# A change to a kernel

A Trainium2 kernel in raw Bass. Each change is traced through the code before it is run; then its result is given, and at the end why.

## The inputs

From the reference program:

~~~python
D_MODEL = 1024
BATCH = 1
SEQ = 256
DEPTH = 2
CHUNK = 64
PLE_DIM = 256
EPS = 1e-6
N_EVEN = (DEPTH + 1) // 2
N_ODD = DEPTH // 2
MIX_WIDTH = D_MODEL
A_HEADS = 8
A_HEAD_DIM = MIX_WIDTH // 2 // A_HEADS
A_WIDTH = A_HEADS * A_HEAD_DIM
GMLP_BLOCK = 128
B_WIDTH = MIX_WIDTH - A_WIDTH
CONV_W = 3
AB_IN = 2 * A_WIDTH + 3 * B_WIDTH
C_HEAD_DIM = 128
C_HEADS = D_MODEL // C_HEAD_DIM
C_WIDTH = C_HEADS * C_HEAD_DIM
D_FF = ((8 * D_MODEL // 3 + 127) // 128) * 128
N_EXPERTS = 8
TOP_K = 2
E_FF = 7 * D_MODEL // 2
kernel_name = "hybrid_gmlp_shortconv_hgrn2_moe_trunk"
_drawn_inputs = setup_inputs
def setup_inputs(seed: int = 0) -> dict:
    key = jax.random.key(seed)
    ks = iter(jax.random.split(key, 32))
    f32 = jnp.float32
    def nrm(shape, scale):
        return jax.random.normal(next(ks), shape, f32) * scale
    return {
        "x": nrm((BATCH, SEQ, D_MODEL), 1.0),
        "p": nrm((DEPTH, BATCH, SEQ, PLE_DIM), 1.0),
        "norm_g": 1.0 + nrm((DEPTH, 4, D_MODEL), 0.1),
        "w_in_ab": nrm((N_EVEN, D_MODEL, AB_IN), D_MODEL ** -0.5),
        "a_ln_g": 1.0 + nrm((N_EVEN, A_WIDTH), 0.1),
        "a_ln_b": nrm((N_EVEN, A_WIDTH), 0.1),
        "a_ws": nrm((N_EVEN, A_HEADS, GMLP_BLOCK, GMLP_BLOCK), GMLP_BLOCK ** -0.5),
        "a_bs": 1.0 + nrm((N_EVEN, A_HEADS, GMLP_BLOCK), 0.1),
        "b_conv": nrm((N_EVEN, CONV_W, B_WIDTH), CONV_W ** -0.5),
        "w_out_ab": nrm((N_EVEN, MIX_WIDTH, D_MODEL), MIX_WIDTH ** -0.5),
        "ffn_w_gu": nrm((N_EVEN, D_MODEL, 2 * D_FF), D_MODEL ** -0.5),
        "ffn_w_down": nrm((N_EVEN, D_FF, D_MODEL), D_FF ** -0.5),
        "w_in_c": nrm((N_ODD, D_MODEL, 4 * C_WIDTH), D_MODEL ** -0.5),
        "lb_param": nrm((DEPTH, C_WIDTH), 0.5),
        "c_onorm_g": 1.0 + nrm((N_ODD, C_WIDTH), 0.1),
        "w_out_c": nrm((N_ODD, C_WIDTH, D_MODEL), C_WIDTH ** -0.5),
        "w_router": nrm((N_ODD, D_MODEL, N_EXPERTS), D_MODEL ** -0.5),
        "b_router": nrm((N_ODD, N_EXPERTS), 0.01),
        "e_w_gu": nrm((N_ODD, N_EXPERTS, D_MODEL, 2 * E_FF), D_MODEL ** -0.5),
        "e_w_down": nrm((N_ODD, N_EXPERTS, E_FF, D_MODEL), E_FF ** -0.5),
        "ple_w_proj": nrm((DEPTH, PLE_DIM, D_MODEL), PLE_DIM ** -0.5),
        "ple_w_gate": nrm((DEPTH, D_MODEL, D_MODEL), D_MODEL ** -0.5),
    }
def setup_inputs(seed=0):
    import zlib
    import numpy as np
    out = dict(_drawn_inputs(seed))
    spreads = {}
    factors = {}
    for name, (base, spread) in spreads.items():
        noise = np.random.default_rng([zlib.crc32(name.encode()), seed]).standard_normal(out[name].shape)
        drawn = base * np.exp(spread * noise) if base else spread * noise
        out[name] = __import__('jax').numpy.asarray(drawn.astype(out[name].dtype))
    for name, factor in factors.items():
        out[name] = (out[name] * factor).astype(out[name].dtype)
    return out
~~~

## The kernel

This version passes the check below. Parts that the changes do not touch are left out, as marked.

~~~python
from contextlib import ExitStack
import concourse.bass as bass
from concourse import mybir
ALU = mybir.AluOpType
ACT = mybir.ActivationFunctionType
AXX = mybir.AxisListType.X
F32 = mybir.dt.float32
F32R = mybir.dt.float32r
BF16 = mybir.dt.bfloat16
I32 = mybir.dt.int32
U8 = mybir.dt.uint8
P = 128
# ... lines 13 to 16 left out
N = 512
EPS = 1e-6
V_N00, V_N02, V_N10, V_N12, V_LB0, V_LB1, V_ABS, V_CONV, V_ON, V_COLS = 0, 8, 16, 24, 32, 40, 48, 56, 68, 76
def trunk(nc, x_d, pT_d, columns_d, norm_g, w_in_ab, a_ln_g, a_ln_b, wsT_d, w_out_ab, ffn_w_gu,
          ffn_w_down, w_in_c, c_onorm_g, w_out_c, w_router, b_router, e_w_gu, e_w_down,
          ple_w_proj, ple_w_gate, out_d):
    _, SEQ, D = x_d.shape
    T = SEQ // P
    KT = D // P
    HK = KT // 2
    FF = ffn_w_down.shape[1]
    FB = FF // 256
    E = e_w_down.shape[1]
    EF = e_w_down.shape[2]
    EU = EF // N
    ITEM = 6 * EU
    CAP = 88
    SLOTS = 96
    MAIN = 4 * SLOTS
    XTRA = T * P * 2 // (CAP + 1)
    assert 3 * CAP >= T * P
    ITEMS = E + XTRA
# ... lines 39 to 46 left out
    G_OUTC = G_INC + 16
    G_MOE = G_OUTC + 4
    assert G_MOE % RING == 0 and ITEM % RING == 0 and G_MOE % RAW == 0
    with ExitStack() as ctx:
        def sb(name, shape, dt=F32):
            return ctx.enter_context(nc.sbuf_tensor(name, shape, dt))
        def sem(name):
            return ctx.enter_context(nc.semaphore(name))
# ... lines 55 to 67 left out
        he_last = nc.alloc_sbuf_tensor_at("he_last", [P, MAIN], F32, offset=hT_at)
        he = sb("he", [P, MAIN])
        SC = sb("SC", [P, 9 * 1024 + 8])
        ident = sb("ident", [P, P])
        ident16 = sb("ident16", [P, P], BF16)
        ones = sb("ones", [P, P], BF16)
        before = sb("before", [P, P], BF16)
# ... lines 75 to 77 left out
        zeros = sb("zeros", [P, N], BF16)
# ... lines 79 to 91 left out
        PS = ctx.enter_context(nc.psum_tensor("PS", [P, 8, N], F32))
# ... lines 93 to 115 left out
        selT = junk[:, :].bitcast(F32).rearrange("p (t n) -> p t n", t=T)[:, :, MAIN:N]
# ... lines 117 to 133 left out
        acc = area(0, 2).rearrange("p (t n) -> p t n", t=T)
# ... lines 135 to 154 left out
        ye = raw[:, 0, 0:D]
        moved_at = SC[:, 4 * 1024 + T * P + T * P // 2:4 * 1024 + 2 * T * P]
        sel = SC[:, 4 * 1024:4 * 1024 + T * P].rearrange("p (t c) -> p t c", t=T)
        sel16 = SC[:, 4 * 1024 + T * P:4 * 1024 + T * P + T * P // 2].bitcast(BF16).rearrange("p (t c) -> p t c", t=T)
# ... lines 159 to 161 left out
        hi_done, lo_done, used = sem("hi_done"), sem("lo_done"), sem("used")
# ... lines 163 to 175 left out
        x_ready, y_half = sem("x_ready"), sem("y_half")
# ... lines 177 to 181 left out
        silu_done, h_ready, cur_step = sem("silu_done"), sem("h_ready"), sem("cur_step")
        hT_psum, hT_act, hT_ready = sem("hT_psum"), sem("hT_act"), sem("hT_ready")
        pT_act, pT_ready = sem("pT_act"), sem("pT_ready")
# ... lines 185 to 188 left out
            sem("fT_psum"), sem("fT_act"), sem("k_ready"), sem("qT_psum"), sem("qT_act"))
        qk_ready, at_done, attn_ready, gate_half = sem("qk_ready"), sem("at_done"), sem("attn_ready"), sem("gate_half")
        o_done, o_sq, o_ready = sem("o_done"), sem("o_sq"), sem("o_ready")
        met, fifth_done = sem("met"), sem("fifth_done")
        exp_ask, exp_done = sem("exp_ask"), sem("exp_done")
# ... lines 194 to 199 stand in the diff
        ye_act, sc_done, acc_done = sem("ye_act"), sem("scattered"), sem("acc_done")
        x_stored, src_ready, x_rows, rows_held = sem("x_stored"), sem("src_ready"), sem("x_rows"), sem("rows_held")
        rows_turned, rows_clear = sem("rows_turned"), sem("rows_clear")
        last_landed = sem("last_landed")
        rows_zero, rows_psum, dst_ready, y_evac, rows_written, y_loaded, y_seen = (
            sem("rows_zero"), sem("rows_psum"), sem("dst_ready"), sem("y_evac"), sem("rows_written"), sem("y_loaded"),
# ... lines 206 to 210 left out
        def raw_slot(g):
            return g % RAW if g < G_MOE else g % RING
        def raw_part(g, s):
            k = raw_slot(g)
            return raw[:, k, s * HW:(s + 1) * HW] if k < RAW else more_raw[k - RAW][:, s * HW:(s + 1) * HW]
# ... lines 216 to 226 left out
        Y_OUT, Y_FFN, Y_PLE0, Y_OUTC, Y_MOE, Y_PLE1 = 0, 2, 5, 7, 9, 10
# ... lines 228 to 244 left out
        block = ctx.enter_context(nc.Block())
        @block.sync
        def _(sp):
            def load(g, src, turns=0, first=False):
                back = RAW if g < G_MOE or first else RING
                for s in range(2):
# ... lines 251 to 254 left out
                    sp.dma_start(raw_part(g, s), src[:, part]).then_inc(raw_full[raw_slot(g)][s], 16)
# ... lines 256 to 300 left out
            def unit_gu(g, e, u, turns, first=False):
                for q in range(4):
                    if first and q == RAW:
                        sp.wait_ge(o_ready, T)
                    src = e_w_gu[bass.ds(e, 1), bass.ds(u * 4 + q, 1), :, :]
                    load_whole(g + q, src.rearrange("e g p n -> p (e g n)"), turns, first and q < RAW)
            def unit_down(g, e, u, turns):
                for j in range(2):
                    src = dn[bass.ds(e, 1), bass.ds(u * (N * D) + 2 * j * P * D, 2 * P * D)]
                    load_whole(g + j, src.rearrange("e (p m) -> p (e m)", p=P), turns)
# ... lines 311 to 320 left out
            for j in range(5):
                src = ple_w_gate[4 + j - 1] if j else ple_w_proj[1].rearrange("(p r) n -> p (r n)", p=P)
                sp.wait_ge(used, 2 * (G_MOE - RING + j + 1))
# ... lines 324 to 328 left out
            last_item = sp.value_load(itab[0:1, 0:1], min_val=E - 1, max_val=ITEMS - 1)
# ... lines 330 to 343 left out
        def _(pool):
# ... lines 345 to 356 left out
            pool.memset(zeros[:, :], 0.0).then_inc(consts, 1)
# ... lines 358 to 403 left out
            pool.memset(xg_rows[0:SLOTS, :], 0.0).then_inc(rows_clear, 1)
# ... lines 405 to 426 left out
            last_item = pool.value_load(itab[0:1, 0:1], min_val=E - 1, max_val=ITEMS - 1)
# ... lines 428 to 442 left out
        def _(pe):
# ... lines 444 to 530 left out
            for h in range(AH):
                o = PS[:, 2 + h // 4, (h % 4) * P:(h % 4 + 1) * P].rearrange("p (t d) -> p t d", t=T)
                m = pe.matmul(o, wsT[:, h, :], vc[:, :, h * AD:(h + 1) * AD], start=True, stop=True,
                              skip_group_check=True)
# ... lines 535 to 577 left out
            def ffn_last(g, n):
                pe.wait_ge(hT_ready, n)
                pe.wait_ge(lo_done, 2 * g + 2)
                for t in range(T):
                    for c in range(2):
                        for r in range(2):
                            m = down_part(g, r, c, t, False, r == 1, hT_last)
                            if t == T - 1 and c == 1:
                                m.then_inc(used, 1)
                        if not (t == T - 1 and c == 1):
                            m.then_inc(y_half, 1)
# ... lines 589 to 614 left out
            pe.wait_ge(hT_ready, FB - 1)
# ... lines 616 to 619 left out
            def proj_half(layer, g, kk, turns=0, counts=(1, 1)):
                pe.wait_ge(lo_done, turns * 2 * RING + (2 * g + kk + 1))
                for c in range(2):
                    for t in range(T):
                        a_hi, a_lo = (v[:, kk * T + t, :] for v in pT_split[layer])
                        w = slice(kk * D + c * N, kk * D + (c + 1) * N)
                        m = split_matmul(PS[:, embed_banks[layer][2 * c + t], :], a_hi, a_lo,
                                         w_hi[:, g % RING, w], w_lo[:, g % RING, w], kk == 0, kk == 1)
                if counts[kk]:
                    m.then_inc(used, counts[kk])
# ... lines 630 to 633 left out
            pe.wait_ge(pT_ready, 1)
# ... lines 635 to 643 left out
            def proj_part(n, s):
# ... lines 645 to 648 left out
                m.then_inc(used, 1)
            def proj_quarter(n, s, t):
# ... lines 651 to 654 left out
                if t == T - 1:
                    m.then_inc(used, 1)
# ... lines 657 to 663 left out
            def level(n):
                pe.wait_ge(qk_ready, n + 1)
                for hd in range(HEADS):
                    for t in range(T):
# ... lines 668 to 673 left out
                        elif n == 7:
                            c = (hd % 4 * T + t) * (P // 2)
                            half = slice(t * P, t * P + P // 2)
                            m = pe.matmul(PS[0:P // 2, level_bank(7) + hd // 4, c:c + P // 2], kT[:, hd, half],
                                          qT[:, hd, t * P + P // 2:(t + 1) * P], start=True, stop=True,
                                          skip_group_check=True)
                        elif n == 6:
                            for m_ in range(2):
                                a = m_ * (P // 2)
                                c = (hd % 4 * T + t) * (P // 2) + m_ * 32
                                m = pe.matmul(PS[a:a + 32, level_bank(6) + hd // 4, c:c + 32],
                                              kT[:, hd, t * P + a:t * P + a + 32],
                                              qT[:, hd, t * P + a + 32:t * P + a + 64], start=True, stop=True,
                                              skip_group_check=True)
# ... lines 688 to 734 left out
            def weigh_values(t):
                pe.wait_ge(attn_ready, t + 1)
                for hd in range(HEADS):
                    o = PS[:, o_bank(t) + hd // 4, (hd % 4) * P:(hd % 4 + 1) * P]
                    m = pe.matmul(o, attn[:, hd, t, :], iv[:, t, hd * HD:(hd + 1) * HD], start=True, stop=(t == 0),
                                  skip_group_check=True)
                    if t == 1:
                        m = pe.matmul(o, attx[:, hd, :], iv[:, 0, hd * HD:(hd + 1) * HD], start=False, stop=True,
                                      skip_group_check=True)
# ... lines 744 to 765 left out
            for t in range(T):
# ... lines 767 to 770 left out
                for k in range(KT):
# ... lines 772 to 775 left out
                    m = pe.matmul(PS[:, 0, t * E:(t + 1) * E], x_cols[:, t, k, :], wr[:, k, :],
                                  start=(k == 0), stop=(k == KT - 1), skip_group_check=True)
# ... lines 778 to 781 left out
            pe.matmul(PS[:, 1, 0:E], before[:, :], chosen[:, 0, :], start=True, stop=True, skip_group_check=True)
            pe.matmul(PS[:, 1, E:2 * E], before[:, :], chosen[:, 1, :], start=True, stop=False, skip_group_check=True)
            pe.matmul(PS[:, 1, E:2 * E], ones[:, :], chosen[:, 0, :], start=False, stop=True,
                      skip_group_check=True).then_inc(cnt_done, 1)
            pe.matmul(PS[:, 4, 0:E], ones[:, :], chosen[:, 0, :], start=True, stop=False, skip_group_check=True)
            pe.matmul(PS[:, 4, 0:E], ones[:, :], chosen[:, 1, :], start=False, stop=True,
                      skip_group_check=True).then_inc(total_done, 1)
            def gather(quarter):
                for k in (2 * quarter, 2 * quarter + 1):
                    for t in range(T):
                        m = pe.matmul(PS[:, GATHERED[quarter], (k % 2) * P:(k % 2) * P + CAP], xn[:, t, k * P:(k + 1) * P],
                                      sel[:, t, 0:CAP], start=(t == 0), stop=(t == T - 1), skip_group_check=True)
# ... lines 794 to 800 stand in the diff
                for t in range(T):
                    for a in range(2):
                        for c in range(0, CAP, 32):
                            end = min(c + 32, CAP)
# ... lines 805 to 817 stand in the diff
                paired = w.rearrange("p (j c r) -> p j r c", j=2, r=2)
                for b in range(4):
                    for f in range(4):
                        m = pe.matmul(PS[32 * f:32 * (f + 1), side, b * SLOTS:b * SLOTS + CAP], paired[:, b // 2, b % 2, 32 * f:32 * (f + 1)],
                                      xe[:, k, :], start=(k == 0 and b == 0), stop=(k == KT - 1), skip_group_check=True)
                return m
            def unit_gu(g, turns, sides=(0, 1), quarters=False):
                for side in sides:
                    for k in range(KT):
                        h, j = k // HK, k % HK
                        if quarters and j % 2 == 0:
                            pe.wait_ge((xg_act, xg_ready)[j // 2], h + 1)
                        granule = g + 2 * side + h
                        if j == 0:
                            landed(granule, turns)
                        m = feature_strips(side, k, raw_part(granule, j // 2)[:, j % 2 * N:(j % 2 + 1) * N])
                        if j % 2:
# ... lines 835 to 917 stand in the diff
            for quarter in range(4):
                gather(quarter)
            unit_gu(G_MOE, 0, (0,), True)
# ... lines 921 to 938 stand in the diff
                scatter(1, c)
            turn_x(4, 0, True)
            hold(6, 0)
            for t in range(T):
                for j in range(4):
                    if t == 0 and j == 2:
                        turn_x(4, 1, True)
                    seg(G_MOE + 1 + j, OUT_FINAL + j // 2, j % 2, t, j % 2 == 0, j % 2 == 1, 5 * T, j % 2 == 1)
        @block.scalar
        def _(act):
            def hi(g, turns=0):
                for s in range(2):
                    part = slice(s * HW, (s + 1) * HW)
                    if g >= RING:
                        act.wait_ge(used, turns * 2 * RING + (2 * (g - RING) + s + 1))
                    act.wait_ge(raw_full[raw_slot(g)][s], raw_count(g, turns))
                    act.activation(w_hi[:, g % RING, part], raw_part(g, s), ACT.Copy).then_inc(hi_done, 1)
            def product(g, turns=0):
                act.wait_ge(used, turns * 2 * RING + 2 * g)
# ... lines 958 to 960 left out
            def xT_half(t, n, v, b, final=False):
                act.wait_ge(xT_psum, 2 * T * n + 2 * t + b + 1)
                if v is None:
                    act.activation(xT_hi[:, HK * b:HK * (b + 1), t * P:(t + 1) * P],
                                   PS[:, tile_bank(t, final) + b, :].rearrange("p (k c) -> p k c", k=HK),
                                   ACT.Copy).then_inc(xT_act, 1)
# ... lines 967 to 1018 left out
            act.activation(cT[:, :, 2:SEQ + 2], PS[:, 2:4, :].rearrange("p b (k s) -> p (b k) s", k=2),
                           ACT.Copy).then_inc(cT_ready, 1)
# ... lines 1021 to 1023 left out
            act.activation(xT_hi[:, HK:KT, :], ybT, ACT.Copy).then_inc(yb_act, 1)
# ... lines 1025 to 1028 left out
            act.activation(xT_hi[:, 0:HK, :], PS[:, 0:2, :].rearrange("p b (k s) -> p (b k) s", k=2),
                           ACT.Copy).then_inc(ya_act, 1)
            his(14, 16)
            for c in range(2):
                act.wait_ge(y_half, Y_OUT + c + 1)
# ... lines 1034 to 1043 left out
            def silu(b):
# ... lines 1045 to 1047 left out
                m.then_inc(silu_done, 1)
            def hT(n, b):
                act.wait_ge(hT_psum, n)
                act.activation(hT_hi[:, :], PS[:, b, :], ACT.Copy).then_inc(hT_act, 1)
# ... lines 1052 to 1080 left out
            act.wait_ge(hT_psum, FB)
            act.activation(hT_last[0], PS[:, 0, :].rearrange("p (k c) -> p k c", k=HK), ACT.Copy).then_inc(hT_act, 1)
            def pT(n):
                act.wait_ge(p_full, 16 * n)
                act.activation(pT_split[n - 1][0], pT_in.rearrange("p (k c) -> p k c", c=P), ACT.Copy).then_inc(pT_act, 1)
# ... lines 1086 to 1089 left out
            for c in range(2):
                act.wait_ge(y_half, Y_FFN + c + 1)
                square_psum(0, c)
            act.wait_ge(y_half, Y_FFN + 3)
# ... lines 1094 to 1101 left out
            for t in range(T):
                if t:
                    his(54, 56)
                for c in range(2):
                    if t == 0:
                        act.wait_ge(y_half, Y_PLE0 + c + 1)
# ... lines 1108 to 1156 left out
            act.activation(attn[0:P // 2, :, :, P // 2:P].rearrange("p h t n -> p (h t) n"),
                           PS[0:P // 2, level_bank(7):level_bank(7) + 2, :].rearrange("p b (g n) -> p (b g) n", n=P // 2),
                           ACT.Copy).then_inc(attn_ready, 1)
# ... lines 1160 to 1179 left out
            def x_columns(t):
                act.wait_ge(xT_psum, 2 * T * 5 + 2 * t + 2)
                act.activation(x_cols[:, t, HK:KT, :],
                               PS[:, tile_bank(t, False) + 1, :].rearrange("p (k c) -> p k c", k=HK), ACT.Copy).then_inc(columns_by_act, 1)
            def scale_x(t):
                act.wait_ge(rstd_ready, 3 * T + t + 1)
                act.activation(xn[:, t, :], x[:, t, :], ACT.Copy, scale=rstd(3, t)).then_inc(xn_ready, 1)
            for c in range(2):
                act.wait_ge(y_half, Y_OUTC + c + 1)
# ... lines 1189 to 1200 left out
            for quarter in (0, 2):
                act.wait_ge(gat_done, quarter + 1)
                for k in (2 * quarter, 2 * quarter + 1):
                    m = act.activation(xe[:, k, :], PS[:, GATHERED[quarter], (k % 2) * P:(k % 2) * P + CAP], ACT.Copy,
# ... lines 1205 to 1208 left out
            def xg(n):
                act.wait_ge(rows_turned, n)
                for k in range(HK):
                    m = act.activation(xe[:, k, :], xg_turned[:, k, 0:CAP], ACT.Copy,
                                       scale=vcol[:, V_N12 + k:V_N12 + k + 1])
                m.then_inc(go_act, 1)
            def unit_silu():
                act.activation(sg[:, 0:MAIN].rearrange("p (b c) -> p b c", c=SLOTS)[:, :, 0:CAP], gate_out, ACT.Silu).then_inc(silu_done, 1)
            def hi_last(j):
                for s in range(2):
# ... lines 1219 to 1247 stand in the diff
                        act.sem_inc(go_act, 1)
                if last:
# ... lines 1250 to 1255 stand in the diff
                    for t in range(T):
                        act.activation(acc[:, t, :], acc[:, t, :], ACT.Copy, scale=by_rank[:, 0, t:t + 1]).then_inc(acc_scaled, 1)
                else:
                    with act.Fori(0, EU - 2) as u:
                        unit(u, False)
                unit(EU - 2, None if last else True)
            item(0, False, True)
            act.wait_ge(table_ready, 1)
            last_item = act.value_load(itab[0:1, 0:1], min_val=E - 1, max_val=ITEMS - 1)
            with act.Fori(1, last_item) as i:
# ... lines 1266 to 1277 stand in the diff
                    square_y(t, c, acc[:, t, c * N:(c + 1) * N])
            square_acc(0)
            xT_half(0, 6, None, 0, True)
            product(G_MOE + 1, ended)
            xT_half(0, 6, None, 1, True)
            square_acc(1)
            for c in range(2):
                act.wait_ge(y_half, Y_PLE1 + c + 1)
# ... lines 1286 to 1288 left out
            for c in range(2):
                product(G_MOE + 3 + 2 * c, ended)
                gate(1, c, True)
        @block.vector
        def _(dve):
# ... lines 1294 to 1297 left out
            def settle():
                dve.wait_ge(dve_step, count[0])
# ... lines 1300 to 1329 left out
            def weigh_y(t, c, gains, src):
                dve.wait_ge(gain_full, 16 * {1: 1, 2: 2, 4: 3, 5: 4}[gains])
                m = dve.tensor_tensor(yx[:, t, c, :] if gains == 5 else yg[t][:, c, :], src, gain[:, c * N:(c + 1) * N], ALU.mult)
                emit(m)
                if t == T - 1 and c == 1 and gains < 5:
                    settle()
                    dve.sem_inc(gain_free, 1)
# ... lines 1337 to 1346 stand in the diff
                    xc = x[:, t, c * N:(c + 1) * N]
                    dve.scalar_tensor_tensor(out=xc, in0=yx[:, t, c, :] if stage == 4 else yg[t][:, c, :], scalar=y_rstd(t), in1=xc,
                                             op0=ALU.mult, op1=ALU.add).then_inc(x_ready, 1)
            def xT_half(t, n, v, b, final=False):
                dve.wait_ge(xT_act, 2 * T * (5 if final else n) + 2 * t + b + 1)
                if v is None:
# ... lines 1353 to 1377 left out
            dve.sem_inc(exp_ask, 1)
# ... lines 1379 to 1415 left out
            dve.wait_ge(used, 2 * (G_AB + 6))
# ... lines 1417 to 1443 left out
            dve.sem_inc(ybT_ready, 1)
# ... lines 1445 to 1464 left out
            for c in range(2):
                dve.wait_ge(y_half, Y_OUT + c + 1)
# ... lines 1467 to 1471 left out
            for c in range(2):
                dve.wait_ge(used, 2 * (G_OUT + 3 + c))
# ... lines 1474 to 1482 left out
            def hidden(n, b):
                dve.wait_ge(silu_done, n)
# ... lines 1485 to 1488 left out
                m.then_inc(h_ready, 1)
            def hT(n, b):
                dve.wait_ge(hT_act, n)
                dve.tensor_tensor(hT_lo[:, :], PS[:, b, :], hT_hi[:, :].bitcast(F32), ALU.subtract).then_inc(hT_ready, 1)
# ... lines 1493 to 1515 left out
            dve.wait_ge(hT_act, FB)
            dve.tensor_tensor(hT_last[1], PS[:, 0, :].rearrange("p (k c) -> p k c", k=HK), hT_last[0].bitcast(F32),
                              ALU.subtract).then_inc(hT_ready, 1)
            def pT(n):
                dve.wait_ge(pT_act, n)
                up, low = pT_split[n - 1]
                dve.tensor_tensor(low, pT_in.rearrange("p (k c) -> p k c", c=P), up.bitcast(F32),
                                  ALU.subtract).then_inc(pT_ready, 1)
# ... lines 1524 to 1532 left out
            for c in range(2):
                dve.wait_ge(y_half, Y_FFN + c + 1)
# ... lines 1535 to 1537 left out
            dve.wait_ge(y_half, Y_FFN + 3)
            weigh_psum(1, 0, 2)
            dve.wait_ge(used, 2 * G_PLE0)
# ... lines 1541 to 1655 left out
            for c in range(2):
                dve.wait_ge(y_half, Y_OUTC + c + 1)
# ... lines 1658 to 1664 left out
            for c in range(2):
                dve.wait_ge(used, 2 * (G_OUTC + 2 + 2 * c))
# ... lines 1667 to 1692 left out
            dve.sem_inc(lg_max, 1)
# ... lines 1694 to 1701 left out
            m.then_inc(sel_ready, 1)
            dve.wait_ge(sel_ready, 1)
# ... lines 1704 to 1727 left out
            def compare():
                for t in range(T):
                    m = dve.tensor_scalar(sel16[:, t, 0:CAP], iota_c[:, 0:CAP], cur[:, 0, t:t + 1], None, ALU.is_equal)
                m.then_inc(sel_ready, 1)
# ... lines 1732 to 1738 left out
            def xg(n):
# ... lines 1740 to 1743 left out
                m.then_inc(go_dve, 1)
# ... lines 1745 to 1747 left out
            def unit_hidden(n):
                dve.wait_ge(silu_done, n)
                dve.wait_ge(hT_ready, n - 1)
                dve.tensor_tensor(hid_cols[:, :, 0:CAP], sg[:, 0:MAIN].rearrange("p (b c) -> p b c", c=SLOTS)[:, :, 0:CAP], up_out,
                                  ALU.mult).then_inc(h_ready, 1)
            def unit_turn(n, finished=None, block=he):
                dve.wait_ge(h_ready, n)
                if finished is not None:
                    dve.wait_ge(used, finished)
                dve.tensor_copy(block[:, :], hh[:, 0:MAIN]).then_inc(hT_ready, 1)
            def lo_last(j):
                for s in range(2):
                    part = slice(s * HW, (s + 1) * HW)
                    dve.wait_ge(hi_done, 2 * (G_MOE + j) + s + 1)
                    dve.tensor_tensor(w_lo[:, j, part], last_raw[:, j, part], w_hi[:, j, part].bitcast(F32),
                                      ALU.subtract).then_inc(lo_done, 1)
            def tables():
                dve.wait_ge(lg_exp, 1)
                step(dve.tensor_tensor(ex, ex, chosen, ALU.mult))
                step(dve.tensor_reduce(mx, ex.rearrange(tE, t=T), AXX, ALU.add))
                step(dve.reciprocal(mx, mx))
                step(dve.tensor_tensor(gates.rearrange(tE, t=T), ex.rearrange(tE, t=T), mx.unsqueeze(2).broadcast_to([P, T, E]),
                                       ALU.mult))
                step(dve.tensor_copy(tab[1][:, :, 1:E + 1], gates.rearrange(tE, t=T)))
                head = rt[:, 368:368 + 2 + XTRA]
                whiches = [rt[:, a:a + XTRA * E].rearrange("p (j e) -> p j e", j=XTRA) for a in (192, 128)]
                which = whiches[0]
                named = moved_at[:, 0:XTRA * E].rearrange("p (j e) -> p j e", j=XTRA)
                moved = moved_at[:, 0:XTRA * T * E].rearrange("p (j t e) -> p j t e", j=XTRA, t=T)
                ordinal = [rt[:, 112 + k * XTRA:112 + (k + 1) * XTRA] for k in range(2)]
                every = [P, XTRA, T, E]
                for k in range(2):
                    step(dve.tensor_tensor(pair, later, by_col(overs[k]), ALU.mult))
                    step(dve.tensor_reduce(places[k], pair, AXX, ALU.add))
                    step(dve.tensor_reduce(head[:, k:k + 1], overs[k], AXX, ALU.add))
                step(dve.tensor_scalar(places[1], places[1], head[:, 0:1], None, ALU.add))
                step(dve.tensor_scalar(head[:, 0:1], head[:, 0:1], head[:, 1:2], float(E - 1), ALU.add, ALU.add))
                emit(dve.memset(head[:, 1:2], float(E - 1)))
                for k in range(2):
                    step(dve.tensor_tensor(whiches[k], places[k].unsqueeze(1).broadcast_to([P, XTRA, E]),
                                           iota_c[:, 0:XTRA].unsqueeze(2).broadcast_to([P, XTRA, E]), ALU.is_equal))
                    step(dve.tensor_tensor(whiches[k], whiches[k], overs[k].unsqueeze(1).broadcast_to([P, XTRA, E]), ALU.mult))
                    step(dve.tensor_reduce(ordinal[k], whiches[k], AXX, ALU.add))
                step(dve.scalar_tensor_tensor(out=ordinal[0], in0=ordinal[1], scalar=2.0, in1=ordinal[0], op0=ALU.mult,
                                              op1=ALU.add))
                step(dve.tensor_scalar(ordinal[0], ordinal[0], float(CAP), None, ALU.mult))
                step(dve.tensor_tensor(which, whiches[0], whiches[1], ALU.add))
                step(dve.tensor_tensor(named, which, iota_c[:, 0:E].unsqueeze(1).broadcast_to([P, XTRA, E]), ALU.mult))
                step(dve.tensor_reduce(head[:, 2:2 + XTRA], named, AXX, ALU.add))
                further, further_rank = (v[:, :, E + 1:E + 1 + XTRA] for v in (row, row_rank))
                for v, extra in ((slot.rearrange(tE, t=T), tab[0][:, :, E + 1:E + 1 + XTRA]),
                                 (gates.rearrange(tE, t=T), tab[1][:, :, E + 1:E + 1 + XTRA]), (rows, further),
                                 (row_ranks, further_rank)):
                    step(dve.tensor_tensor(moved, v.unsqueeze(1).broadcast_to(every),
                                           which.unsqueeze(2).broadcast_to(every), ALU.mult))
                    step(dve.tensor_reduce(extra.rearrange("p t j -> p j t"), moved, AXX, ALU.add))
                passed = ordinal[0].unsqueeze(1).broadcast_to([P, T, XTRA])
                emit(dve.tensor_tensor(further, further, passed, ALU.add))
                step(dve.tensor_tensor(tab[0][:, :, E + 1:E + 1 + XTRA], tab[0][:, :, E + 1:E + 1 + XTRA], passed,
                                       ALU.subtract))
                dve.tensor_copy(itab[0:1, 0:2 + XTRA], head[0:1, :]).then_inc(table_ready, 1)
            def rank_gates(last_item):
                dve.wait_ge(rows_psum, last_item + 1)
                dve.wait_ge(dst_ready, last_item + 1)
# ... lines 1812 to 1816 left out
                dve.sem_inc(rank_ready, 1)
            def add_rows():
                for t in range(T):
                    dve.wait_ge(acc_scaled, t + 1)
                    dve.scalar_tensor_tensor(out=acc[:, t, :], in0=xn[:, t, :], scalar=by_rank[:, 1, t:t + 1],
                                             in1=acc[:, t, :], op0=ALU.mult, op1=ALU.add).then_inc(acc_done, 1)
                dve.wait_ge(acc_done, T)
            def next_rows(i):
                dve.wait_ge(rows_psum, i + 1)
                dve.wait_ge(dst_ready, i + 1)
                dve.tensor_scalar(held[0:CAP, :], PS[0:CAP, 3, 0:1], marks[0:CAP, 3:4], None, ALU.add).then_inc(rows_held, 1)
# ... lines 1828 to 1830 left out
            def item(i, last):
                if not last:
                    dve.wait_ge(rows_psum, i + 2)
                    dve.tensor_scalar(origin[0:CAP, :], PS[0:CAP, 3, 1:2], float(SEQ), None, ALU.add).then_inc(src_ready, 1)
                def unit(u, end):
                    unit_hidden(i * EU + u + (FB + 2))
                    if end:
                        xg(i + 1)
                    else:
                        dve.sem_inc(go_dve, 1)
                    if end:
                        dve.wait_ge(rows_held, i + 1)
                        dve.wait_ge(rows_written, i * 16 + 16)
# ... lines 1844 to 1850 stand in the diff
                    rank_gates(i)
# ... lines 1852 to 1857 stand in the diff
                    with dve.Fori(0, EU - 2) as u:
                        unit(u, False)
                    turn_xg(i + 1)
                unit(EU - 2, None if last else True)
                if not last:
                    unit_hidden(i * EU + EU + (FB + 1))
                    dve.sem_inc(go_dve, 1)
# ... lines 1865 to 1875 stand in the diff
            with dve.Fori(1, last_item) as i:
# ... lines 1877 to 1911 stand in the diff
            embed_half(1, 0, 1)
            embed(1, 1)
_INS = ["x", "p", "norm_g", "w_in_ab", "a_ln_g", "a_ln_b", "a_ws", "a_bs", "b_conv", "w_out_ab", "ffn_w_gu",
        "ffn_w_down", "w_in_c", "lb_param", "c_onorm_g", "w_out_c", "w_router", "b_router", "e_w_gu", "e_w_down",
        "ple_w_proj", "ple_w_gate"]
_LAID_OUT = ["x", "pT", "columns", "norm_g", "w_in_ab", "a_ln_g", "a_ln_b", "a_wsT", "w_out_ab", "ffn_w_gu",
# ... lines 1918 to 1954 left out
~~~

## The check

Each version is built for the chip and then run in the instruction-level simulator with its race detector on. The run must end, and the outputs must be finite and agree with the reference within bounds. A version can fail by a data race, a semaphore race, a deadlock, NaN or inf, wrong values, a read of memory that it has not written, or a refusal by the build. The simulator fills memory that was never written with NaN and refuses most reads of bytes that still belong to an earlier tile.

## Change 1, to the kernel above

~~~diff
--- before.py
+++ after.py
@@ -194,6 +194,7 @@
         lg_done, lg_max, lg_exp, sel_cnt, cnt_done, table_ready = (
             sem("lg_done"), sem("lg_max"), sem("lg_exp"), sem("sel_cnt"), sem("cnt_done"), sem("table_ready"))
         sel_ready, tsel_psum, selT_ready = sem("sel_ready"), sem("tsel_psum"), sem("selT_ready")
+        y_clear = sem("y_clear")
         gat_done, xg_act, xg_ready = sem("gathered"), sem("xg_act"), sem("xg_ready")
         ye_rest = sem("ye_rest")
         go_act, go_dve = sem("go_act"), sem("go_dve")
@@ -794,7 +795,7 @@
                 m.then_inc(gat_done, 1)
             def turn_sel():
                 for t in range(T):
-                    m = pe.matmul(PS[0:CAP, 3, t * P:(t + 1) * P], sel16[:, t, 0:CAP], ident16[:, :], start=True, stop=True,
+                    m = pe.matmul(PS[0:CAP, 2, t * P:(t + 1) * P], sel16[:, t, 0:CAP], ident16[:, :], start=True, stop=True,
                                   skip_group_check=True)
                 m.then_inc(tsel_psum, 1)
             def turn_rows():
@@ -805,13 +806,6 @@
                             m = pe.matmul(PS[c:end, 3, 0:2], sel16[:, t, c:end], pick[:, t, a, :],
                                           start=(t == 0 and a == 0), stop=(t == T - 1 and a == 1), skip_group_check=True)
                 m.then_inc(rows_psum, 1)
-            def strips(bank, tokens, w, start, stop):
-                for k in range(SLOTS // 32):
-                    pe.matmul(PS[SLOTS:P, bank, k * P:(k + 1) * P], tokens[k], w[:, MAIN:N], start=start and k == 0, stop=stop,
-                              skip_group_check=True)
-                    m = pe.matmul(PS[32 * k:32 * (k + 1), bank, 0:MAIN], tokens[k], w[:, 0:MAIN], start=start, stop=stop,
-                                  skip_group_check=True)
-                return m
             def landed(g, turns):
                 pe.wait_ge(raw_full[raw_slot(g)][0], raw_count(g, turns))
             def feature_strips(side, k, w):
@@ -835,83 +829,57 @@
                             m.then_inc(used, 1)
             def turned_tokens(b, block=he):
                 return [block[:, b * SLOTS + a:b * SLOTS + a + 32] for a in range(0, SLOTS, 32)]
-            def down_round(g, j, r, c, start, stop, block=he):
-                return strips(4 + c, turned_tokens(2 * j + r, block), raw_part(g + j, r)[:, c * N:(c + 1) * N], start, stop)
-            def wide_round(g, j, r, start):
-                tokens, w = turned_tokens(2 * j + r), raw_part(g + j, r)
-                def bank4(k):
-                    return pe.matmul(PS[32 * k:32 * (k + 1), 4, :], tokens[k], w[:, 0:N], start=start, stop=True,
-                                     skip_group_check=True)
-                def bank5(k):
-                    return pe.matmul(PS[32 * k:32 * (k + 1), 5, 0:N // 2], tokens[k], w[:, N:N + N // 2], start=start,
-                                     stop=True, skip_group_check=True)
-                def rest(k):
-                    c = k % 2 * (N // 2)
-                    return pe.matmul(PS[SLOTS:P, 4 + k // 2, c:c + N // 2], tokens[k], w[:, N + N // 2:2 * N],
-                                     start=start and k != 1, stop=True, skip_group_check=True)
-                rest(0)
-                bank4(0)
-                bank5(1)
-                rest(1)
-                bank4(1)
-                bank5(2)
-                rest(2)
-                bank5(0)
-                return bank4(2)
-            def unit_down(g, n, turns, first=False):
+            def bank4(k, tokens, w):
+                return pe.matmul(PS[32 * k:32 * (k + 1), 4, :], tokens[k], w[:, 0:N], start=False, stop=True,
+                                 skip_group_check=True)
+            def bank5(k, tokens, w):
+                return pe.matmul(PS[32 * k:32 * (k + 1), 5, 0:N // 2], tokens[k], w[:, N:N + N // 2], start=False,
+                                 stop=True, skip_group_check=True)
+            def rest(k, tokens, w):
+                c = k % 2 * (N // 2)
+                return pe.matmul(PS[SLOTS:P, 4 + k // 2, c:c + N // 2], tokens[k], w[:, N + N // 2:2 * N], start=False,
+                                 stop=True, skip_group_check=True)
+            def wide_round(g, j, r):
+                both = turned_tokens(2 * j + r), raw_part(g + j, r)
+                rest(0, *both)
+                bank4(0, *both)
+                bank5(1, *both)
+                rest(1, *both)
+                bank4(1, *both)
+                bank5(2, *both)
+                rest(2, *both)
+                bank5(0, *both)
+                return bank4(2, *both)
+            def unit_down(g, n, turns):
                 pe.wait_ge(hT_ready, n)
                 for j in range(2):
                     landed(g + j, turns)
                     for r in range(2):
-                        m = wide_round(g, j, r, first and j == 0 and r == 0)
-                        m.then_inc(used, 1)
-            def unit_down_last(g, n, turns, first=False):
-                pe.wait_ge(hT_ready, n)
-                for j in range(2):
-                    landed(g + j, turns)
-                    for r in range(2):
-                        for c in range(2):
-                            m = down_round(g, j, r, c, first and j == 0 and r == 0, True)
-                        m.then_inc(used, 1)
+                        wide_round(g, j, r).then_inc(used, 1)
             def last_down(g, n, turns):
                 pe.wait_ge(hT_ready, n)
-                for j, r, c in ((0, 0, 0), (0, 0, 1), (0, 1, 0), (0, 1, 1), (1, 0, 0), (1, 1, 0), (1, 0, 1), (1, 1, 1)):
-                    if r == 0 and c == 0:
-                        landed(g + j, turns)
-                    m = down_round(g, j, r, c, False, j == 1 and r == 1, he_last)
-                    if c == 1:
-                        m.then_inc(used, 1)
-                    elif j == 1 and r == 1:
-                        m.then_inc(y_half, 1)
-            def item(i, last, first=False):
-                if first:
-                    pe.wait_ge(silu_done, FB + 1)
-                    unit_gu(G_MOE + 4, 0, (0,))
-                else:
-                    pe.wait_ge(h_ready, i * EU + (FB + 1))
-                    unit_gu(G_MOE + 4, i * EU, (0,))
-                if last:
-                    turn_sel()
-                else:
-                    pe.wait_ge(sel_ready, i + 3)
-                    turn_rows()
-                if first:
-                    pe.wait_ge(h_ready, FB + 1)
-                unit_gu(G_MOE + 4, i * EU, (1,))
-                pe.wait_ge(y_evac, i + 1)
-                down = unit_down_last if last else unit_down
-                down(G_MOE + 8, i * EU + (FB + 1), i * EU, True)
-                with pe.Fori(1, EU - 1 if last else EU) as u:
-                    pe.wait_ge(go_act, i * EU + u)
-                    pe.wait_ge(go_dve, i * EU + u)
-                    pe.wait_ge(h_ready, i * EU + u + (FB + 1))
-                    unit_gu(G_MOE + 4, i * EU + u)
-                    down(G_MOE + 8, i * EU + u + (FB + 1), i * EU + u)
-                if last:
-                    pe.wait_ge(pT_ready, 2)
-                    proj_half(1, G_MOE, 0, 0, (0, 2))
-                    pe.wait_ge(selT_ready, 1)
-                    last_down(G_MOE + ITEM - 2, i * EU + (FB + EU), i * EU)
+                rounds = [(turned_tokens(2 * j + r, he_last), raw_part(g + j, r)) for j in range(2) for r in range(2)]
+                for n, both in enumerate(rounds):
+                    if n % 2 == 0:
+                        landed(g + n // 2, turns)
+                    bank4(0, *both)
+                    rest(0, *both)
+                    bank4(1, *both)
+                    rest(1, *both)
+                    m = bank4(2, *both)
+                m.then_inc(y_half, 1)
+                for both in rounds:
+                    bank5(0, *both)
+                    rest(2, *both)
+                    bank5(1, *both)
+                    bank5(2, *both).then_inc(used, 1)
+            def unit(i, n):
+                pe.wait_ge(go_act, n + 1)
+                pe.wait_ge(go_dve, n + 1)
+                pe.wait_ge(h_ready, n + (FB + 1))
+                unit_gu(G_MOE + 4, n)
+                pe.wait_ge(y_clear, i + 1)
+                unit_down(G_MOE + 8, n + (FB + 1), n)
             warm(3)
             pe.wait_ge(xn_ready, T)
             pe.wait_ge(sel_ready, 1)
@@ -921,18 +889,27 @@
             pe.wait_ge(sel_ready, 2)
             turn_rows()
             unit_gu(G_MOE, 0, (1,))
-            item(0, False, True)
             pe.wait_ge(table_ready, 1)
             last_item = pe.value_load(itab[0:1, 0:1], min_val=E - 1, max_val=ITEMS - 1)
-            with pe.Fori(1, last_item) as i:
-                item(i, False)
-            item(last_item, True)
+            with pe.Fori(0, last_item + 1) as i:
+                pe.wait_ge(sel_ready, i + 3)
+                turn_rows()
+                with pe.Fori(0, EU - (i >= last_item)) as u:
+                    unit(i, i * EU + u)
+            turn_sel()
+            pe.wait_ge(pT_ready, 2)
+            pe.wait_ge(h_ready, last_item * EU + (EU + FB))
+            proj_half(1, G_MOE, 0, 0, (0, 2))
+            last_down(G_MOE + ITEM - 2, last_item * EU + (FB + EU), last_item * EU)
             def scatter(t, c):
                 pe.matmul(PS[:, (4, 1)[t] + c, :], selT[0:CAP, t, :], ye[0:CAP, c * N:(c + 1) * N], start=True, stop=True,
                           skip_group_check=True).then_inc(sc_done, 1)
             for c in range(2):
                 pe.wait_ge(ye_act, c + 1)
-                pe.wait_ge(ye_rest, c + 1)
+                if c == 0:
+                    pe.wait_ge(selT_ready, 1)
+                else:
+                    pe.wait_ge(ye_rest, 2)
                 scatter(0, c)
             proj_half(1, G_MOE, 1, 0, (0, 2))
             for c in range(2):
@@ -1219,29 +1196,27 @@
                     part = slice(s * HW, (s + 1) * HW)
                     act.activation(w_hi[:, j, part], last_raw[:, j, part], ACT.Copy).then_inc(hi_done, 1)
             act.activation(wr[:, 0, 0:1], ones[:, 0:1], ACT.Silu)
-            def output(g, turns):
+            def output(i, g, turns):
                 product(g, turns)
                 banks = PS[:, 4:6, :].rearrange("p b n -> p (b n)")
                 act.activation(yo[0:SLOTS, 0:768], banks[0:SLOTS, 0:768], ACT.Copy)
                 for k in range(3):
                     m = act.activation(yo[32 * k:32 * (k + 1), 768:D], banks[SLOTS:P, 256 * k:256 * (k + 1)], ACT.Copy)
                 m.then_inc(y_evac, 1)
+                act.wait_ge(y_evac, i + 1)
+                for c in range(2):
+                    m = act.activation(PS[:, 4 + c, :], zeros[:, :], ACT.Copy)
+                m.then_inc(y_clear, 1)
             def item(i, last, first=False):
                 product(G_MOE + 2, i * EU)
                 unit_silu()
+                act.sem_inc(go_act, 1)
                 if not first:
-                    act.sem_inc(go_act, 1)
                     act.wait_ge(rows_written, i * 16)
-                output(G_MOE + 4, i * EU)
-                if last:
-                    act.wait_ge(tsel_psum, 1)
-                    act.activation(selT[0:CAP, :, :], PS[0:CAP, 3, 0:T * P].rearrange("p (t c) -> p t c", t=T),
-                                   ACT.Copy).then_inc(selT_ready, 1)
+                output(i, G_MOE + 4, i * EU)
                 def unit(u, end):
                     product(G_MOE + 8, i * EU + u)
                     unit_silu()
-                    if last and end is None:
-                        pT(2)
                     if end:
                         xg(i + 1)
                     else:
@@ -1250,6 +1225,8 @@
                     act.wait_ge(last_landed, 16 * 5)
                     for u in range(EU - 2):
                         unit(u, False)
+                        if u == 0:
+                            pT(2)
                         hi_last(u)
                     act.wait_ge(rank_ready, 1)
                     act.wait_ge(y_loaded, 32)
@@ -1266,12 +1243,13 @@
                 item(i, False)
             item(last_item, True)
             ended = last_item * EU + EU
-            for c in range(2):
-                if c == 0:
-                    act.wait_ge(y_half, Y_MOE + 1)
-                else:
-                    product(G_MOE, ended)
-                act.activation(ye[0:SLOTS, c * N:c * N + MAIN], PS[0:SLOTS, 4 + c, 0:MAIN], ACT.Copy).then_inc(ye_act, 1)
+            act.wait_ge(tsel_psum, 1)
+            act.activation(selT[0:CAP, :, :], PS[0:CAP, 2, 0:T * P].rearrange("p (t c) -> p t c", t=T),
+                           ACT.Copy).then_inc(selT_ready, 1)
+            act.wait_ge(y_half, Y_MOE + 1)
+            act.activation(ye[0:SLOTS, 0:N], PS[0:SLOTS, 4, :], ACT.Copy).then_inc(ye_act, 1)
+            product(G_MOE, ended)
+            act.activation(ye[0:SLOTS, N:N + N // 2], PS[0:SLOTS, 5, 0:N // 2], ACT.Copy).then_inc(ye_act, 1)
             def square_acc(t):
                 for c in range(2):
                     act.wait_ge(acc_done, T + 2 * t + c + 1)
@@ -1337,10 +1315,12 @@
             def weigh_psum(t, c, gains):
                 dve.wait_ge(y_squared, 2 * T * {1: 0, 2: 1, 4: 2}[gains] + 2 * t + c + 1)
                 weigh_y(t, c, gains, PS[:, 4 + 2 * t + c, :])
-            def stats_y(k, t):
+            def stats_y(k, t, meanwhile=None):
                 dve.wait_ge(y_squared, 2 * T * k + 2 * t + 2)
                 dve.tensor_scalar(mean("y", k, t), ss[:, t:t + 1], ss[:, T + t:T + t + 1], EPS, ALU.add,
                                   ALU.add).then_inc(mean_ready, 1)
+                if meanwhile is not None:
+                    meanwhile()
                 dve.wait_ge(y_rstd_ready, T * k + t + 1)
             def add_y(stage, t):
                 for c in range(2):
@@ -1844,7 +1824,6 @@
                         dve.tensor_copy(dst[0:CAP, :], held[0:CAP, :]).then_inc(dst_ready, 1)
                     if last and end is None:
                         unit_turn(i * EU + u + (FB + 2), None, he_last)
-                        pT(2)
                     else:
                         unit_turn(i * EU + u + (FB + 2), (i * EU + u) * (2 * RING) + 2 * (G_MOE + 10))
                 if last:
@@ -1852,6 +1831,8 @@
                 if last:
                     for u in range(EU - 2):
                         unit(u, False)
+                        if u == 0:
+                            pT(2)
                         lo_last(u)
                     add_rows()
                 else:
@@ -1865,11 +1846,12 @@
             def last_turn(i):
                 unit_turn(i * EU + (FB + 1), (i * EU - 1) * (2 * RING) + 2 * (G_MOE + 10))
             step(dve.memset(hid_cols[:, :, CAP:SLOTS], 0.0))
+            tables()
             dve.wait_ge(used, 2 * (G_MOE + 4))
             unit_hidden(FB + 1)
+            dve.sem_inc(go_dve, 1)
             next_rows(0)
             unit_turn(FB + 1)
-            tables()
             item(0, False)
             dve.wait_ge(table_ready, 1)
             last_item = dve.value_load(itab[0:1, 0:1], min_val=E - 1, max_val=ITEMS - 1)
@@ -1877,35 +1859,38 @@
                 next_rows(i)
                 last_turn(i)
                 item(i, False)
+            dve.sem_inc(sel_ready, 1)
             last_turn(last_item)
             item(last_item, True)
             ended = last_item * EU + EU
-            for c in range(2):
-                if c == 0:
+            for k in range(3):
+                if k == 0:
                     dve.wait_ge(y_half, Y_MOE + 1)
-                else:
+                elif k == 2:
                     dve.wait_ge(used, ended * 2 * RING + 2 * G_MOE)
-                for k in range(3):
-                    m = dve.tensor_copy(ye[32 * k:32 * (k + 1), c * N + MAIN:(c + 1) * N], PS[SLOTS:P, 4 + c, k * P:(k + 1) * P])
-                m.then_inc(ye_rest, 1)
+                c = k % 2 * (N // 2)
+                m = dve.tensor_copy(ye[32 * k:32 * (k + 1), N + N // 2:2 * N], PS[SLOTS:P, 4 + k // 2, c:c + N // 2])
+                if k:
+                    m.then_inc(ye_rest, 1)
             def add_acc(t):
                 for c in range(2):
                     dve.wait_ge(sc_done, 2 * t + c + 1)
                     part = acc[:, t, c * N:(c + 1) * N]
                     dve.scalar_tensor_tensor(out=part, in0=PS[:, (4, 1)[t] + c, :], scalar=cur[:, 0, t:t + 1], in1=part,
                                              op0=ALU.mult, op1=ALU.add).then_inc(acc_done, 1)
-            def weigh_acc(t):
-                for c in range(2):
-                    dve.wait_ge(acc_done, T + 2 * t + c + 1)
-                    weigh_y(t, c, 5, acc[:, t, c * N:(c + 1) * N])
+            def weigh_acc(t, c):
+                dve.wait_ge(acc_done, T + 2 * t + c + 1)
+                weigh_y(t, c, 5, acc[:, t, c * N:(c + 1) * N])
             add_acc(0)
-            weigh_acc(0)
-            stats_y(3, 0)
+            weigh_acc(0, 0)
+            stats_y(3, 0, lambda: weigh_acc(0, 1))
+            settle()
             add_y(4, 0)
             add_acc(1)
             xT(0, 6, None, True)
-            weigh_acc(1)
-            stats_y(3, 1)
+            weigh_acc(1, 0)
+            stats_y(3, 1, lambda: weigh_acc(1, 1))
+            settle()
             add_y(4, 1)
             embed_half(1, 0, 0)
             xT(1, 6, None, True)
~~~

### Trace

1. Hunks in order.
- New semaphore `y_clear`.
- `turn_sel` writes bank 2 instead of bank 3.
- `strips`, `down_round` and `unit_down_last` are removed. `bank4`, `bank5` and `rest` always use `start=False`.
- `last_down` is reordered so that bank 4 finishes first, with one `y_half`.
- PE's `item` becomes `unit(i, n)` inside nested `Fori` loops, with `turn_rows` in every item.
- `scatter` waits on `selT_ready` for c == 0 and on `ye_rest` 2 for c == 1.
- ACT `output` clears banks 4 and 5 from `zeros`, and `go_act` is also incremented in the first item.
- `selT` is evacuated from bank 2 after the last item, and `pT(2)` moves to u == 0.
- ACT fills `ye` columns 0:512 and 512:768. DVE fills 768:1024 in three copies.
- DVE `tables()` moves earlier, and there are extra increments of `go_dve` and `sel_ready`.
- `weigh_acc` and `stats_y` are interleaved.

2. Does `start=False` everywhere add onto old sums? `output(i, ...)` waits on `product(G_MOE + 4, i*EU)`, reads banks 4 and 5, waits `y_evac` i+1, then writes zeros to both banks and increments `y_clear`. PE waits `y_clear` i+1 before each `unit_down`. The Trainium skill's PSUM page says a matmul without `first_mm` adds where the bit is set and overwrites where it is clear, so a zero seed is right both ways on trn2. ACT writes leave the bits alone. The sums start from zero.

3. Can the clear land over a sum still being built? Take RING as 6, matching `ITEM = 6 * EU`. The prologue leaves `used` at 2(G_MOE+4). Unit n adds 8 for gate/up and 4 for down. After unit iEU-1, `used` is 2(G_MOE+4)+12iEU, which is exactly what `output(i)` waits for. The next down needs `y_clear` i+1. The handoff is closed for i = 0, a middle item and the last.

4. Go counts. ACT gives 1 at the start of each item plus EU-1 from the units, so before unit n = iEU it reaches iEU+1, and unit iEU+EU-1 needs (i+1)EU, given by `xg(i+1)`. DVE gives 1 after `unit_hidden(FB + 1)`, EU-1 per item, and 1 after the next item's first hidden block. PE waits n+1 on both. The last item runs EU-1 units, up to n = last·EU+EU-2, needing last·EU+EU-1. The counts agree.

5. `sel_ready`. PE waits i+3 for i = 0..last. `next_rows(0)` should lead to 3 and the loop to last+2 (the increments are in left-out lines, as the old waits imply). The new `dve.sem_inc(sel_ready, 1)` gives last+3, so no deadlock shows here.

6. The extra `turn_rows` of the last item writes `PS[c:end, 3, 0:2]`. `rank_gates(last_item)` waits for `rows_psum` only up to last+1, while this run is number last+2. Does `rank_gates` touch bank 3 or an operand of `turn_rows`? Its body is left out; this stays open and carries no verdict.

7. `turn_sel` and `selT`. PE writes bank 2 and increments `tsel_psum`. ACT waits 1 and copies from bank 2 into `selT`, then increments `selT_ready`. Gate and up outputs use banks 0 and 1, down uses 4 and 5, so bank 2 does not meet them. The wait in `scatter(0, 0)` covers its `selT` operand.

8. `last_down` counts. Before it, `used` is 2(G_MOE+4)+12(ended-1) = 12·ended+2G_MOE-4. `proj_half` with counts (0, 2) and kk = 0 adds nothing. Four increments reach 12·ended+2G_MOE, matching `product(G_MOE, ended)` and DVE's k == 2 wait. `y_half` comes once, as `Y_PLE1` = `Y_MOE`+1 needs. All three `bank4` and both `rest` 0 and 1 of each round precede that increment, so bank 4 is complete.

9. `ye` coverage. ACT copies bank 4 partitions 0:96 to columns 0:512 and bank 5 partitions 0:96 to 512:768. DVE copies k = 0 from bank 4, columns 0:256, k = 1 from bank 4, columns 256:512, and k = 2 from bank 5, columns 0:256, always at partitions 96:128. `rest(k)` wrote those same places. ACT and DVE on bank 4 together use different quadrants, which the PSUM page allows.

10. What releases bank 4 for `scatter(0, 0)`? It writes `PS[:, (4, 1)[t] + c, :]`, that is, bank 4, all 128 partitions and 512 columns, with `start=True`. Its waits are `pe.wait_ge(ye_act, 1)` and `pe.wait_ge(selT_ready, 1)`. Both are incremented by ACT. The old code also waited `ye_rest` 1 there. Columns 0:512 of `ye` no longer need DVE, but bank 4 still has DVE readers: k = 0 and k = 1 read `PS[SLOTS:P, 4, ...]`, partitions 96:128.

11. Is there an indirect order from those DVE reads to `scatter(0, 0)`? DVE starts k = 0 on `y_half`, and its only increments are `ye_rest` at k = 1 and k = 2. ACT reaches its first `ye_act` through `tsel_psum` and the same `y_half`, with no wait on `ye_rest`. PE between `y_half` and the scatter only issues bank 5 matmuls, with no DVE wait. PE's `ye_rest` 2 comes at c == 1, after `scatter(0, 0)` has been issued. No chain exists. DVE reads partitions 96:128 of bank 4 while PE may write that quadrant and bank. The PSUM page calls that overlap a collision, and a late read would also take scattered data as the expert's columns 768:1024.

12. Remaining places. `scatter(0, 1)` waits `ye_act` 2 and `ye_rest` 2, covering bank 5's readers. `scatter(1, c)` writes banks 1 and 2; `selT`'s read of bank 2 precedes `selT_ready`. `stats_y` with `meanwhile` emits the second `weigh_acc` before waiting for `y_rstd_ready`, then `settle()` orders `yx` before `add_y`. `tables()` still waits `lg_exp` and runs before the first `table_ready` wait.

13. Ranking. The missing order of step 11 exists on every schedule, and each party is printed. Step 6 is possible and of the same kind, earlier in the run. No printed count points to a deadlock. The forecast is an unordered PE write against DVE reads of PSUM bank 4, reported as a data race.

Verdict before the run: it fails with a data race (chance of passing: 5 in 100).

### Result

The version failed with a data race.

~~~text
PsumBankConflict: PSUM bank conflict (core 0): PE WRITE(PS) and the earlier DVE READ(PS) both use PSUM bank 4, partitions 96-127, and nothing orders them: the earlier instruction is DVE instruction #808 and engine PE is only synchronized with DVE instructions through #806.
Prior Instruction I-6710 : DVE TensorCopy out=[dt.float32@raw_set+197376:[[6144, 32], [1, 256]]] in=[dt.float32@PS_set+395520:[[4096, 32], [1, 256]]]  update:S[ye_rest]++1
Current Instruction I-4318 :  PE Matmult wait:S[selT_ready]>=1 out=[dt.float32@PS_set+2048:[[4096, 128], [1, 512]]] in=[dt.float32@raw_set:[[6144, 88], [1, 512]], dt.float32@junk_set+384:[[1024, 88], [1, 128]]] start_tensor_calc=True stop_tensor_calc=True tile_size=(128, 128) tile_position=(0, 0)  update:S[scattered]++1
~~~

## Trying a fix

Step 11 found this fault. The message's DVE read starts at element 395520, which is 96 * 4096 + 4 * 512 + 256: the k = 1 copy, which carries `ye_rest` 1. The PE write is `scatter(0, 0)`, whose printed waits name only ACT's `ye_act` and `selT_ready`. It also needs `ye_rest` 1.

~~~diff
--- before.py
+++ after.py
@@ -909,6 +909,5 @@
                 if c == 0:
                     pe.wait_ge(selT_ready, 1)
-                else:
-                    pe.wait_ge(ye_rest, 2)
+                pe.wait_ge(ye_rest, c + 1)
                 scatter(0, c)
             proj_half(1, G_MOE, 1, 0, (0, 2))
~~~

`ye_rest` reaches 1 when the k = 1 copy ends, after k = 0 in DVE's order, so both bank 4 reads precede `scatter(0, 0)`. The wait for 2 at c == 1 stays. DVE reaches k = 1 from `y_half` alone, and PE sends that before the scatter, so no cycle forms. The remaining risk is a later fault that this one hid, around the interleaved `weigh_acc` or in left-out lines. The run got past the place of step 6 without a report. Chance of passing: 87 in 100.

The patched version passed the check.

The pass confirms that `ye_rest` 1 was the missing order, that no deadlock comes of it, and that the simulator finds no later fault; the patched version was not run on a chip. The patch cures the fault. It gives up only the unsafe overlap of `scatter(0, 0)` with DVE's bank 4 copies and keeps the rest of the change. The printed code shows no second place to mend.

## Why change 1 failed

The deciding rule is from the Trainium skill's PSUM page: a TensorE write while VectorE reads the same bank × quadrant raises `PSUM_COLLISION` and can spoil the read, so a chip can be harmed whenever the two overlap; not run. Before the change, `pe.wait_ge(ye_rest, c + 1)` stood before both scatters of t = 0, so it released the bank as well as the `ye` operand.

The trace in hindsight. Steps 10 and 11 decided it, with the right bank, quadrant and copies. Step 3 rested on an assumed `RING` of 6, and step 5 on left-out increments in `next_rows`. Step 6 left open whether the last item's extra `turn_rows` meets `rank_gates`. The patched version keeps that code and passed the simulator, so the checker found no fault there; nothing shows it for a chip. The pass also supports the counts of steps 4, 5 and 8 in the simulator, and those of step 3 as far as the assumed `RING` holds.

To carry over. When a change drops or delays a semaphore wait because the operand no longer needs that producer, check whether the same wait also released the PSUM bank that the next matmul overwrites, for every engine still reading or writing that bank and quadrant.
